# A change to a kernel

A Trainium2 kernel in raw Bass. Each change is traced through the code before it is run; then its result is given, and at the end why.

## The inputs

From the reference program:

~~~python
D_MODEL = 2048
BATCH = 1
SEQ = 256
DEPTH = 2
D_MIX = D_MODEL
ATTN_HEAD_DIM = 64
ATTN_Q_HEADS = (D_MIX // 2) // ATTN_HEAD_DIM
ATTN_KV_HEADS = ATTN_Q_HEADS // 8
ATTN_Q_WIDTH = ATTN_Q_HEADS * ATTN_HEAD_DIM
ATTN_KV_WIDTH = ATTN_KV_HEADS * ATTN_HEAD_DIM
WINDOW = 128
ATTN_BLOCK = WINDOW
ROPE_THETA = 10000.0
HGRN_HEAD_DIM = 128
HGRN_HEADS = (D_MIX // 4) // HGRN_HEAD_DIM
HGRN_WIDTH = HGRN_HEADS * HGRN_HEAD_DIM
MLSTM_HEAD_DIM = 128
MLSTM_HEADS = (D_MIX // 4) // MLSTM_HEAD_DIM
MLSTM_WIDTH = MLSTM_HEADS * MLSTM_HEAD_DIM
MLSTM_CONV = 4
CHUNK = 64
IN_SIZES = (ATTN_Q_WIDTH, ATTN_KV_WIDTH, ATTN_KV_WIDTH,
            HGRN_WIDTH, HGRN_WIDTH, HGRN_WIDTH, HGRN_WIDTH,
            2 * MLSTM_WIDTH, MLSTM_WIDTH, MLSTM_WIDTH, MLSTM_HEADS, MLSTM_HEADS)
IN_DIM = sum(IN_SIZES)
MIX_OUT = ATTN_Q_WIDTH + HGRN_WIDTH + MLSTM_WIDTH
PEER_HEADS = 8
PEER_NKEYS = 128
PEER_EXPERTS = PEER_NKEYS * PEER_NKEYS
PEER_TOPK = 16
PEER_KEY_DIM = 256
TINY = 1e-30
def setup_inputs(seed: int = 0) -> dict:
    key = jax.random.key(seed)
    ks = jax.random.split(key, 17)
    def nrm(k, shape, scale):
        return jax.random.normal(k, shape, jnp.float32) * scale
    return {
        'x': nrm(ks[0], (BATCH, SEQ, D_MODEL), 1.0),
        'norm_mix': 1.0 + nrm(ks[1], (DEPTH, D_MODEL), 0.02),
        'w_in': nrm(ks[2], (DEPTH, D_MODEL, IN_DIM), D_MODEL ** -0.5),
        'w_out': nrm(ks[3], (DEPTH, MIX_OUT, D_MODEL), MIX_OUT ** -0.5),
        'attn_sinks': nrm(ks[4], (DEPTH, ATTN_Q_HEADS), 0.5),
        'hgrn_lb_logits': nrm(ks[5], (DEPTH, HGRN_WIDTH), 0.5),
        'hgrn_out_norm': 1.0 + nrm(ks[6], (DEPTH, HGRN_WIDTH), 0.02),
        'mlstm_conv': nrm(ks[7], (DEPTH, MLSTM_CONV, 2 * MLSTM_WIDTH), MLSTM_CONV ** -0.5),
        'mlstm_i_bias': nrm(ks[8], (DEPTH, MLSTM_HEADS), 0.1),
        'mlstm_f_bias': jnp.linspace(3.0, 6.0, MLSTM_HEADS, dtype=jnp.float32)[None, :]
                        + nrm(ks[9], (DEPTH, MLSTM_HEADS), 0.1),
        'norm_ffn': 1.0 + nrm(ks[10], (DEPTH, D_MODEL), 0.02),
        'peer_query': nrm(ks[11], (DEPTH, D_MODEL, PEER_HEADS * PEER_KEY_DIM), D_MODEL ** -0.5),
        'peer_sub_keys': nrm(ks[12], (DEPTH, 2, PEER_HEADS, PEER_NKEYS, PEER_KEY_DIM // 2),
                             (PEER_KEY_DIM // 2) ** -0.5),
        'peer_u': nrm(ks[13], (DEPTH, PEER_EXPERTS, D_MODEL), D_MODEL ** -0.5),
        'peer_v': nrm(ks[14], (DEPTH, PEER_EXPERTS, D_MODEL), PEER_TOPK ** -0.5),
        'norm_final': 1.0 + nrm(ks[15], (D_MODEL,), 0.02),
    }
def setup_inputs(seed=0):
    import zlib
    import numpy as np
    out = dict(_drawn_inputs(seed))
    spreads = {}
    factors = {'attn_sinks': 4.618,
     'hgrn_out_norm': 3.004,
     'mlstm_i_bias': 22.761,
     'norm_final': 7.534,
     'norm_ffn': 2.808}
    for name, (base, spread) in spreads.items():
        noise = np.random.default_rng([zlib.crc32(name.encode()), seed]).standard_normal(out[name].shape)
        drawn = base * np.exp(spread * noise) if base else spread * noise
        out[name] = jnp.asarray(drawn.astype(out[name].dtype))
    for name, factor in factors.items():
        out[name] = (out[name] * factor).astype(out[name].dtype)
    return out
~~~

## The kernel

This version passes the check below. Parts that the changes do not touch are left out, as marked.

~~~python
from contextlib import ExitStack
import numpy as np
import concourse.bass as bass
from concourse import mybir
ALU = mybir.AluOpType
ACT = mybir.ActivationFunctionType
F32 = mybir.dt.float32
F32R = mybir.dt.float32r
U32 = mybir.dt.uint32
I32 = mybir.dt.int32
AX_X = mybir.AxisListType.X
P = 128
SEQ, D, DEPTH = 256, 2048, 2
NB = SEQ // P
NC = D // P
EPS, NEG, TINY = 1e-6, -1e30, 1e-30
DH, NQ, NKV = 64, 16, 2
NH = 4
CONV = 4
HEADS, NKEYS, TOPK = 8, 128, 16
# ... lines 21 to 26 left out
NS = len(SLABS)
KV = [name for name, _, _ in SLABS].index("kv")
NO = D // 512
QC = NC // 4
IN_PIECES, PIECES = 4 * NS, 4 * (NS + NO)
RAWS, HIS, LOS = 2, 3, 2
QP = 4
QPIECES = HEADS // 2 * QP
QTAKES = HEADS // 2
LEVELS = [64, 32, 16, 8, 4, 2, 1]
NL = len(LEVELS)
LEVEL_STEP = [9] + [10 + i for i in range(1, NL + 1)]
BATCHES = [(1, 0, 4), (1, 4, 4), (1, 8, 4), (1, 12, 4), (0, 0, 8), (0, 8, 8)]
NBATCH = len(BATCHES)
GROUPS = HEADS * NB
RING = 4
VECTOR_ROWS = TOPK // 2
U_ROWS = GROUPS * TOPK + VECTOR_ROWS
V_ROWS = GROUPS * TOPK - VECTOR_ROWS
U_TURNS, V_TURNS = U_ROWS // RING - 1, V_ROWS // RING
# ... lines 47 to 57 stand in the diff
    def put(name, value):
        a, b = CONST[name]
        c[:, a:b] = value
    put("ident", i == j)
    put("causal", i <= j)
    put("levels", np.concatenate([(i // (2 * L) == j // (2 * L)) & (i % (2 * L) < L) & (j % (2 * L) >= L)
                                  for L in LEVELS], axis=1))
    window = np.concatenate([np.where(j > i, 0.0, NEG), np.where(j <= i, 0.0, NEG)], axis=1)
    put("window", window)
# ... lines 67 to 69 left out
    for name, f in (("cos", np.cos), ("sin", np.sin)):
        put(name, f(ang.astype(np.float64)).reshape(NB, P, half).transpose(1, 0, 2).reshape(P, NB * half))
    a, _ = CONST["pick"]
    for h in range(NH):
        c[h, a + h * P:a + (h + 1) * P] = 1.0
    put("iota", np.arange(TOPK)[None, :])
    return c
class Signal:
    def __init__(self, sem, per_layer, start=0):
        self.sem, self.per_layer, self.start = sem, per_layer, start
    def upto(self, layer, n):
        return layer * self.per_layer + (n + self.start)
def trunk(nc, x, norm_mix, w_in, w_out, attn_sinks, hgrn_lb_logits, hgrn_out_norm, mlstm_conv, mlstm_i_bias,
          mlstm_f_bias, norm_ffn, peer_query, peer_sub_keys, peer_u, peer_v, norm_final, consts, out):
    with ExitStack() as ctx:
        def sb(name, shape, dt=F32):
# ... lines 86 to 92 stand in the diff
        raw0 = sb("raw0", [P, QC * 512])
        hi = [sb(f"hi{i}", [P, QC * 512]) for i in range(HIS)]
        lo = [sb(f"lo{i}", [P, QC * 512]) for i in range(LOS)]
        keysT = sb("keysT", [P, 2 * HEADS, NKEYS])
        gain = sb("gain", [P, D])
        work = sb("work", [P, 4 * NC * 256])
# ... lines 99 to 105 stand in the diff
        lb = sb("lb", [P, 2, NH])
        lbt = sb("lbt", [P, 4, NH])
        qp_odd = sb("qp_odd", [P, 2 * SEQ])
        sinks = sb("sinks", [P, 1, NQ])
# ... lines 110 to 128 left out
        pre = sb("pre", [P, NB, TOPK])
# ... lines 130 to 132 left out
        def const(name):
            a, b = CONST[name]
            return cst[:, a:b]
        ident = const("ident")
# ... lines 137 to 150 left out
        vh = keysT[:, 8:16, :].rearrange("p a n -> p (a n)").rearrange("p (b n) -> p b n", b=NB)
        hgain = keysT[:, 0:4, :].rearrange("p a n -> p (a n)").unsqueeze(1)
# ... lines 153 to 166 left out
        weighted = PS[:, 4:8, 0:2 * (P + 1)].rearrange("p k (i n) -> p k i n", i=2)
        urow = [region(i * D, D) for i in range(RING)]
        vrow = [region((RING + i) * D, D) for i in range(RING)]
        raw = [raw0, gain]
        keys = region(0, D).rearrange("p (a n) -> p a n", a=2 * HEADS)
# ... lines 172 to 177 stand in the diff
        topi = tk[:, 32:64].bitcast(U32).rearrange("p (s k) -> p s k", s=2)
        topif = tk[:, 64:96].rearrange("p (s k) -> p s k", s=2)
        sel = tk[:, 96:112].bitcast(U32)
# ... lines 181 to 194 left out
        def pair(j):
            return PS[:, 2 * (j % 2):2 * (j % 2) + 2, :]
# ... lines 197 to 203 left out
        def width(p):
            return QC * (SLABS[p // 4][2] if p < IN_PIECES else 512)
        def mix_tile(f):
            return f % 4, f // 4
# ... lines 208 to 214 stand in the diff
        small_loaded = signal("small_loaded", 4 * 16)
        hgain_loaded = signal("hgain_loaded", 16)
        small_used = signal("small_used", 1, start=1)
        raw_loaded = [signal(f"raw{i}_loaded", (PIECES // RAWS + 2 - i) * 16) for i in range(RAWS)]
        second_loaded = signal("second_loaded", 16)
        hi_ready = signal("hi_ready", PIECES)
# ... lines 221 to 227 stand in the diff
        x0_final = signal("x0_final", 1)
        x1_final = signal("x1_final", NO)
        sumsq_ready = signal("sumsq_ready", 3, start=1)
# ... lines 231 to 237 left out
        setup_turned = signal("setup_turned", 0)
# ... lines 239 to 245 left out
        level_diff = signal("level_diff", NL + 1)
        level_exp = signal("level_exp", NL + 1)
        level_ops = signal("level_ops", NL + 1)
        level_scored = signal("level_scored", NL + 1)
        level_taken = signal("level_taken", NL + 1)
# ... lines 251 to 291 left out
        query_done = signal("query_done", QPIECES, start=1)
        query_taken = signal("query_taken", QTAKES)
        keyed = signal("keyed", HEADS - 1, start=1)
# ... lines 295 to 311 left out
        waits = {e: signal(f"waits_{e}", 0) for e in ("sp", "pe", "dve", "pool")}
        block = ctx.enter_context(nc.Block())
        def stop_until(engine, name, sem, value):
            engine.wait_ge(sem, value)
            engine.sem_inc(waits[name].sem, 1)
        def layer_of(t, l):
# ... lines 318 to 325 stand in the diff
                def load_piece(p):
                    j, q = p // 4, p % 4
                    mat, c0, n = (w_in, SLABS[j][1], SLABS[j][2]) if j < NS else (w_out, (j - NS) * 512, 512)
                    if p >= RAWS:
                        stop_until(sp, "sp", lo_ready.sem, lo_ready.upto(l, p - RAWS + 1))
                    dst = landing(p)[:, 0:QC * n].rearrange("p (c n) -> p c n", c=QC)
                    src = layer_of(mat, l)[:, q * QC * P:(q + 1) * QC * P, :].rearrange("a (c p) n -> p (a c) n", p=P)
                    m = n if j != KV else 2 * P
                    sp.dma_start(dst[:, :, 0:m], src[:, :, c0:c0 + m]).then_inc(second_loaded.sem if p == 1 else raw_loaded[p % RAWS].sem, 16)
                    if j == KV:
                        g = COLS["gates"]
                        sp.dma_start(dst[:, :, m:n], src[:, :, g:g + 2 * NH]).then_inc(raw_loaded[p % RAWS].sem, 16)
                stop_until(sp, "sp", vidx_ready.sem, vidx_ready.upto(l, 0))
# ... lines 339 to 346 stand in the diff
                sp.dma_start(gate_bias[:, :, 0:NH], layer_of(mlstm_i_bias, l).partition_broadcast(P)).then_inc(small_loaded.sem, 16)
                sp.dma_start(gate_bias[:, :, NH:2 * NH], layer_of(mlstm_f_bias, l).partition_broadcast(P)).then_inc(small_loaded.sem, 16)
                sp.dma_start(hgain, layer_of(hgrn_out_norm, l).partition_broadcast(P)).then_inc(hgain_loaded.sem, 16)
                load_piece(2)
                stop_until(sp, "sp", turned.sem, turned.upto(l, 4))
                load_piece(1)
                stop_until(sp, "sp", gain_used.sem, gain_used.upto(l, 1))
                for p in range(3, IN_PIECES + 4):
                    load_piece(p)
                stop_until(sp, "sp", mixed.sem, mixed.upto(l, 2))
                for s in range(2):
                    for h in range(HEADS):
                        sp.dma_start(keys[:, s * HEADS + h, :], layer_of(peer_sub_keys, l)[:, s, h].rearrange("a n d -> (a n) d")
                                     ).then_inc(keys_loaded.sem, 16)
# ... lines 361 to 366 stand in the diff
                        q = (p - IN_PIECES - 4) // 2
                        sp.dma_start(first_raw[:, q * QC:(q + 1) * QC, :], query_columns(0, q)).then_inc(first_loaded[q].sem, 16)
                def load_query(j):
# ... lines 370 to 377 stand in the diff
            for b, n, part in ((0, 2, slice(0, D)), (1, 4, slice(0, D // 2)), (1, 6, slice(D // 2, D))):
                sp.wait_ge(normed.sem, normed.upto(DEPTH, n))
                sp.dma_start(out[0, b * P:(b + 1) * P, part], hn[:, b, part]).then_inc(stored.sem, 16)
            sp.wait_ge(stored.sem, 16 * 3)
        @block.tensor
        def _(pe):
# ... lines 384 to 390 stand in the diff
                    t = pe.transpose(PS[:, 4 + f % 4, i * P:(i + 1) * P], src[:, b, c * P:(c + 1) * P], ident)
                t.then_inc(turned.sem, 1)
            def turn_mix(l, f):
# ... lines 394 to 404 left out
            def project(l, p):
# ... lines 406 to 408 left out
                w = [m[:, 0:QC * n].rearrange("p (c n) -> p c n", c=QC).bitcast(F32R) for m in (hi[p % HIS], lo[p % LOS])]
                h = [m[:].bitcast(F32R) for m in hT]
                dst = pair(j)
                for i in range(QC):
                    c = QC * q + i
# ... lines 414 to 422 left out
                mm.then_inc(pieces_used.sem, 1)
            for l in range(DEPTH):
                def nothing():
                    pass
                def conv_weights():
                    stop_until(pe, "pe", small_loaded.sem, small_loaded.upto(l, 4 * 16))
                    pe.transpose(PS[:, 7, 0:CONV * 2 * NH], conv_rows[:], ident[0:CONV * 2 * NH, 0:CONV * 2 * NH]).then_inc(conv_turned.sem, 1)
                def level(i):
                    if i == NL:
                        pe.wait_ge(level_taken.sem, level_taken.upto(l, NL))
# ... lines 433 to 437 left out
                        pe.wait_ge(level_ops.sem, level_ops.upto(l, NL + 1))
                        for h in range(NH):
                            mm = pe.matmul(PS[:, 6, h * P:(h + 1) * P], kk_w[:, h, 0:P], qa_w[:, h, P:SEQ], start=True, stop=True)
                    else:
# ... lines 442 to 445 left out
                        d = PS[:, 4 + i % 2, :].rearrange("p (b h g u) -> p b h g u", h=NH, b=NB, u=L)
# ... lines 447 to 451 left out
                def gate_turn():
                    pe.wait_ge(gates_nat.sem, gates_nat.upto(l, 1))
                    for k in range(2):
                        for b in range(NB):
                            mm = pe.transpose(PS[0:NH, 7, k * SEQ + b * P:k * SEQ + (b + 1) * P], gnat[:, b, k * NH:(k + 1) * NH], ident)
                    mm.then_inc(gates_turned.sem, 1)
                def turn_q():
                    pe.wait_ge(rot_done.sem, rot_done.upto(l, 1))
                    pe.wait_ge(level_taken.sem, level_taken.upto(l, NL + 1))
                    pe.wait_ge(gate_rows.sem, gate_rows.upto(l, 1))
                    d = bank(4, 4).rearrange("p (j t) -> p j t", j=NQ // 2)
                    for j in range(NQ // 2):
                        for b in range(NB):
                            mm = pe.transpose(d[:, j, b * P:(b + 1) * P], qrot[:, b, j * P:(j + 1) * P], ident)
# ... lines 466 to 499 left out
                def attend(n):
# ... lines 501 to 504 left out
                    for kb in range(b + 1):
                        for r in range(2):
                            mm = pe.matmul(PS[DH * r:DH * r + DH, 4, 0:nh // 2 * P].rearrange("p (j t) -> p j t", t=P),
                                           kvraw[:, kb, v:v + DH], pt[:, :, r, kb, :], start=(kb == 0), stop=(kb == b))
                    mm.then_inc(attended.sem, 1)
                def spread_m():
                    pe.wait_ge(attn_taken.sem, attn_taken.upto(l, NBATCH))
                    a, _ = CONST["pick"]
                    d = bank(4, 2).rearrange("p (h t) -> p h t", h=NH)
                    for h in range(NH):
                        pe.matmul(d[:, h, :], cst[0:NH, a + h * P:a + (h + 1) * P], rows[0:NH, 3, :], start=True, stop=True)
                    for b in range(NB):
                        for k, r in ((0, 2), (1, 4)):
                            mm = pe.transpose(PS[:, 6, (2 * b + k) * NH:(2 * b + k + 1) * NH],
                                              rows[0:NH, r, b * P:(b + 1) * P], ident[0:NH, 0:NH])
                    mm.then_inc(m_spread.sem, 1)
                def m_scores(i):
# ... lines 522 to 524 left out
                    for j in range(2):
                        h = 2 * i + j
                        pe.matmul(PS[:, base + j, 0:SEQ], cout[:, NH + h, 0:P], cout[:, h, :], start=True, stop=True)
                        mm = pe.matmul(PS[:, base + j, SEQ:SEQ + P], cout[:, NH + h, P:SEQ], cout[:, h, P:SEQ], start=True, stop=True)
# ... lines 529 to 538 left out
                def hgrn_attend():
                    pe.wait_ge(m_taken.sem, m_taken.upto(l, 1))
                    for b in range(NB):
                        for h in range(NH):
                            mm = pe.matmul(PS[:, 4 + b, h * P:(h + 1) * P], hsc[:, 2 * b, h, :], vh[:, 0, h * P:(h + 1) * P],
                                           start=True, stop=(b == 0))
                            if b == 1:
                                mm = pe.matmul(PS[:, 4 + b, h * P:(h + 1) * P], hsc[:, 1, h, :], vh[:, 1, h * P:(h + 1) * P],
# ... lines 547 to 556 left out
                for i in range(NL + 1):
                    steps[LEVEL_STEP[i]] = lambda i=i: level(i)
                steps[LEVEL_STEP[NL] + 1] = gate_turn
# ... lines 560 to 576 left out
                steps[IN_PIECES + 1] = lambda: turn_mixed(3)
                if l == 0:
                    for f in range(4):
                        turn_mix(0, f)
# ... lines 581 to 588 stand in the diff
                    project(l, p)
                    steps.get(p, nothing)()
                def turn_block(g, b):
                    for i in range(4):
                        c = 4 * g + i
                        t = pe.transpose(PS[:, slab_bank(g, b), i * P:(i + 1) * P], hn[:, b, c * P:(c + 1) * P], ident)
# ... lines 595 to 608 left out
                for p in range(IN_PIECES, PIECES):
# ... lines 610 to 617 left out
                    steps.get(p, nothing)()
                    if p == IN_PIECES + 5:
                        pe.wait_ge(keys_loaded.sem, keys_loaded.upto(l, 2 * HEADS * 16))
                        for f in range(4):
                            for i in range(4):
                                mm = pe.transpose(PS[:, 4 + f, i * P:(i + 1) * P], keys[:, 4 * f + i, :], ident)
                            mm.then_inc(keys_turned.sem, 1)
                    if p >= PIECES - 4 and p < PIECES - 1:
                        turn_slab(p - (PIECES - 4))
                ht = [m[:].bitcast(F32R) for m in hT]
                q_out = PS[:, 6:8, :].rearrange("p b (m t) -> p (b m) t", m=2)
                first_w = [[m[s][:].rearrange("p (c n) -> p c n", c=NC // 2).bitcast(F32R) for m in (hi, lo)] for s in range(2)]
                def first_block(b, cs, parts):
                    for c in cs:
                        for x, y in parts:
                            mm = pe.matmul(PS[:, 2 + b, 0:256], ht[x][:, c, b * P:(b + 1) * P], first_w[c // (NC // 2)][y][:, c % (NC // 2), :],
                                           start=(c == 0 and (x, y) == (0, 0)), stop=(c == NC - 1 and (x, y) == (1, 0)))
                    return mm
                def turn_first(b):
                    pe.wait_ge(first_natural.sem, first_natural.upto(l, b + 1))
                    for s in range(2):
                        t = pe.transpose(PS[:, 6, s * SEQ + b * P:s * SEQ + (b + 1) * P],
                                         qp_odd[:, (2 * b + s) * P:(2 * b + s + 1) * P], ident)
                    t.then_inc(first_turned.sem, 1)
                def key_first(b):
                    pe.wait_ge(first_taken.sem, first_taken.upto(l, b + 1))
                    pe.wait_ge(top_taken.sem, top_taken.upto(l, b))
                    for s in range(2):
                        mm = pe.matmul(PS[:, 5, (2 * b + s) * P:(2 * b + s + 1) * P], qpT[0][:, s * SEQ + b * P:s * SEQ + (b + 1) * P],
                                       keysT[:, s * HEADS, :], start=True, stop=True)
                    mm.then_inc(first_keyed.sem, 1)
                def query_odd(s):
                    pe.wait_ge(wq_lo_ready.sem, wq_lo_ready.upto(l, 3 + s))
# ... lines 651 to 655 left out
                    mm.then_inc(query_done.sem, 1)
                def query(i, q):
                    pe.wait_ge(wq_lo_ready.sem, wq_lo_ready.upto(l, QP * i + QP + q + 1))
                    w = [m[:].rearrange("p (c n) -> p c n", c=QC).bitcast(F32R) for m in (hi[q % 2], lo[q % 2])]
                    for j in range(QC):
                        c = QC * q + j
# ... lines 662 to 664 left out
                    mm.then_inc(query_done.sem, 1)
# ... lines 666 to 686 left out
                pe.wait_ge(wq_lo_ready.sem, wq_lo_ready.upto(l, 1))
# ... lines 688 to 691 left out
                pe.wait_ge(wq_hi_ready.sem, wq_hi_ready.upto(l, 2))
# ... lines 693 to 695 left out
                pe.wait_ge(wq_lo_ready.sem, wq_lo_ready.upto(l, 2))
# ... lines 697 to 703 left out
                first_block(1, range(2, NC // 2), every).then_inc(query_done.sem, 1)
                pe.wait_ge(turned_dve.sem, turned_dve.upto(l, 16 + NB * NO))
                first_block(1, range(NC // 2, NC), every).then_inc(query_done.sem, 1)
# ... lines 707 to 736 left out
        def _(act):
            def take_tile(n, f, g, b):
                act.wait_ge(turned.sem, n + 1)
                act.activation(hT[0][:, 4 * g:4 * g + 4, b * P:(b + 1) * P].bitcast(F32R),
                               bank(4 + f % 4).rearrange("p (c t) -> p c t", c=4), ACT.Copy).then_inc(turned_act.sem, 1)
# ... lines 742 to 744 left out
            def round_piece(l, p):
                act.wait_ge(*landed(l, p))
                if p >= HIS:
                    act.wait_ge(pieces_used.sem, pieces_used.upto(l, p - HIS + 1))
                elif p == 0:
                    act.wait_ge(query_done.sem, query_done.upto(l, 0))
# ... lines 751 to 762 left out
            for l in range(DEPTH):
# ... lines 764 to 768 left out
                def drain(j):
                    round_to(4 * j + 6)
                    act.wait_ge(pieces_used.sem, pieces_used.upto(l, 4 * (j + 1)))
# ... lines 772 to 807 left out
                def batch_exps(n):
# ... lines 809 to 820 left out
                    act.activation(probsT, bank(4, 2), ACT.Copy).then_inc(probs_taken.sem, 1)
# ... lines 822 to 830 left out
                for i in range(5, NL + 1):
# ... lines 832 to 843 left out
                act.activation(kT.rearrange("p k t -> p (k t)"), bank(4), ACT.Copy).then_inc(qk_taken_act.sem, 1)
# ... lines 845 to 861 left out
                def take_mixed(g):
                    act.wait_ge(pieces_used.sem, pieces_used.upto(l, IN_PIECES - 3 + g))
                    if g == 0:
                        act.wait_ge(attn_taken.sem, attn_taken.upto(l, NBATCH))
                    for b in range(NB):
                        if g < 2:
                            act.activation(hT[0][:, 4 * g:4 * g + 4, b * P:(b + 1) * P].bitcast(F32R),
                                           hn[:, b, 512 * g:512 * (g + 1)].rearrange("p (c t) -> p c t", c=4), ACT.Copy
# ... lines 870 to 886 left out
                for f in range(4):
                    act.wait_ge(keys_turned.sem, keys_turned.upto(l, f + 1))
                    act.activation(keysT[:, 4 * f:4 * f + 4, :].rearrange("p a n -> p (a n)"), bank(4 + f), ACT.Copy
                                   ).then_inc(keys_taken.sem, 1)
                def round_first(j):
                    r, s = j // 2, j % 2
                    if r == 0:
                        for q in range(2 * s, 2 * s + 2):
                            act.wait_ge(first_loaded[q].sem, first_loaded[q].upto(l, 16))
                        act.wait_ge(pieces_used.sem, pieces_used.upto(l, PIECES - 2 + s))
                    else:
                        act.wait_ge(query_done.sem, query_done.upto(l, j - 1))
# ... lines 899 to 907 stand in the diff
                def square(o):
                    act.wait_ge(out_taken.sem, out_taken.upto(l, o + 1))
                    for b in range(NB):
                        square_block(o, b)
                def take_block(g, b):
                    act.wait_ge(turned.sem, turned.upto(l, 12 + NB * g + b + 1))
                    act.activation(hT[0][:, 4 * g:4 * g + 4, b * P:(b + 1) * P].bitcast(F32R),
                                   bank(slab_bank(g, b)).rearrange("p (c t) -> p c t", c=4), ACT.Copy).then_inc(turned_act.sem, 1)
                def take_slab(g):
                    act.wait_ge(pieces_used.sem, pieces_used.upto(l, PIECES - 3 + g))
                    for b in range(NB):
                        take_block(g, b)
                def take_natural(b):
                    act.activation(qp_odd[:, b * SEQ:(b + 1) * SEQ], PS[:, 2 + b, 0:SEQ], ACT.Copy).then_inc(first_natural.sem, 1)
                def take_first(b):
                    act.wait_ge(first_turned.sem, first_turned.upto(l, b + 1))
                    q, t = (x.rearrange("p (s t) -> p s t", s=2)[:, :, b * P:(b + 1) * P] for x in (qpT[0], bank(6)))
                    act.activation(q, t, ACT.Copy).then_inc(first_taken.sem, 1)
# ... lines 926 to 929 left out
                round_to(PIECES)
# ... lines 931 to 935 left out
                act.wait_ge(pieces_used.sem, pieces_used.upto(l, PIECES))
# ... lines 937 to 946 left out
                act.wait_ge(query_done.sem, query_done.upto(l, 2))
# ... lines 948 to 952 left out
                def take_odd():
                    act.wait_ge(query_done.sem, query_done.upto(l, 4))
                    act.activation(qpT[1], bank(7), ACT.Copy).then_inc(query_taken.sem, 1)
                def take_query(i):
                    act.wait_ge(query_done.sem, query_done.upto(l, QP * i + 2 * QP))
                    act.activation(qpT[0], bank(6), ACT.Copy)
                    act.activation(qpT[1], bank(7), ACT.Copy).then_inc(query_taken.sem, 1)
# ... lines 960 to 965 left out
                def diagonals(h, b, ks, last=False):
# ... lines 967 to 969 left out
                    for k in ks:
                        n = k // 2 if last else k
                        act.wait_ge(v_free.sem, v_free.upto(l, g * TOPK + n - RING + 1))
                        act.activation(diag[:, n % RING, :], ident, ACT.Copy, scale=act_k[:, b, k:k + 1]).then_inc(diag_ready.sem, 1)
# ... lines 974 to 992 left out
                    diagonals(h, 1, range(12, TOPK))
                    gelu(h + 1, 0)
                gate_exp(0, 0)
# ... lines 996 to 1002 stand in the diff
                diagonals(HEADS - 1, 0, range(8))
                if l + 1 < DEPTH:
                    round_piece(l + 1, 0)
                diagonals(HEADS - 1, 0, range(8, TOPK))
                gelu(HEADS - 1, 1)
                diagonals(HEADS - 1, 1, range(0, 8, 2), last=True)
# ... lines 1009 to 1013 left out
                diagonals(HEADS - 1, 1, range(8, TOPK, 2), last=True)
                if l + 1 < DEPTH:
# ... lines 1016 to 1023 left out
                if l + 1 < DEPTH:
# ... lines 1025 to 1027 left out
        def _(pool):
            tables = {"u": peer_u.rearrange("l e d -> (l e) d"), "v": peer_v.rearrange("l e d -> (l e) d")}
            for l in range(DEPTH):
# ... lines 1031 to 1055 left out
                stop_until(pool, "pool", wq_lo_ready.sem, wq_lo_ready.upto(l, QP))
# ... lines 1057 to 1070 left out
                with pool.Fori(0, HEADS - 1) as h:
# ... lines 1072 to 1080 left out
        def _(dve):
            def bc(ap, shape):
                return ap.to_broadcast(shape)
            for s in (u_free, v_free, gain_used, wq_lo_ready, small_used, top_taken, vidx_ready, sum_taken):
# ... lines 1085 to 1087 left out
            dve.wait_ge(const_loaded.sem, 32)
            dve.drain()
            dve.wait_ge(setup_turned.sem, 1)
            z = lb_all[:, 0]
            dve.tensor_copy(z.rearrange("p l h -> p (l h)"), PS[:, 7, 0:DEPTH * NH])
# ... lines 1093 to 1095 left out
            for i in range(DEPTH):
                dve.tensor_tensor(z[:, i, :], z[:, i, :], lbt[:, 0, :], ALU.subtract)
# ... lines 1098 to 1103 left out
            for i in range(DEPTH):
# ... lines 1105 to 1108 left out
            dve.tensor_tensor(z[:, 0, :], lbt[:, 2, :], lbt[:, 2, :], ALU.subtract)
            dve.tensor_tensor(z[:, 1, :], lbt[:, 0, :], lbt[:, 2, :], ALU.subtract)
# ... lines 1111 to 1133 left out
            def take_tile(n, f, g, b):
                hi_part, lo_part = (h[:, 4 * g:4 * g + 4, b * P:(b + 1) * P] for h in hT)
                dve.wait_ge(turned_act.sem, n + 1)
                dve.tensor_tensor(lo_part.bitcast(F32R), bank(4 + f % 4).rearrange("p (c t) -> p c t", c=4), hi_part, ALU.subtract).then_inc(turned_dve.sem, 1)
# ... lines 1138 to 1140 left out
            def split_piece(l, p):
                dve.wait_ge(hi_ready.sem, hi_ready.upto(l, p + 1))
                if p >= LOS:
                    dve.wait_ge(pieces_used.sem, pieces_used.upto(l, p - LOS + 1))
                dve.tensor_tensor(lo[p % LOS][:, 0:width(p)].bitcast(F32R), landing(p)[:, 0:width(p)], hi[p % HIS][:, 0:width(p)],
                                  ALU.subtract).then_inc(lo_ready.sem, 1)
# ... lines 1147 to 1157 left out
            for l in range(DEPTH):
                done = [1 if l == 0 else 2]
                def split_to(n):
                    for p in range(done[0], n):
# ... lines 1162 to 1169 stand in the diff
                dve.memset(hsc, 0.0)
                dve.wait_ge(conv_turned.sem, conv_turned.upto(l, 1))
                dve.tensor_copy(conv_w[:].rearrange("p j m -> p (j m)"), PS[:, 7, 0:CONV * 2 * NH]).then_inc(conv_ready.sem, 1)
# ... lines 1173 to 1196 left out
                def difference(i):
                    w = wts[i % 2]
                    if i < NL:
# ... lines 1200 to 1202 left out
                        dve.tensor_tensor(wl, m, cl, ALU.subtract)
                        d = dve.tensor_tensor(wr, cr, m, ALU.subtract)
                    else:
                        d = dve.tensor_tensor(w[:, :, 0:P], bc(cum[:, :, P - 1:P], [P, NH, P]), cum[:, :, 0:P], ALU.subtract)
                    d.then_inc(level_diff.sem, 1)
                def weigh(i):
                    dve.wait_ge(level_exp.sem, level_exp.upto(l, i + 1))
                    if i > 0:
                        dve.wait_ge(level_scored.sem, level_scored.upto(l, min(i, NL)))
                    w = wts[i % 2]
                    if i < NL:
# ... lines 1214 to 1220 left out
                def take_level(i):
                    stop_until(dve, "dve", level_scored.sem, level_scored.upto(l, i + 1))
                    o = hsc[:, 0:2].rearrange("p b h t -> p (b h t)")
                    if i < NL:
                        a, L = CONST["levels"][0] + i * P, LEVELS[i]
                        n = P // (2 * L)
                        m = cst[:, a:a + P].rearrange("p (g u) -> p g u", u=2 * L)[:, :, L:2 * L]
                        m = m.bitcast(I32).unsqueeze(1).to_broadcast([P, NB * NH, n, L])
                        o = o.rearrange("p (x g u) -> p x g u", x=NB * NH, u=2 * L)[:, :, :, L:2 * L]
                        d = PS[:, 4 + i % 2, :].rearrange("p (x g u) -> p x g u", x=NB * NH, u=L)
                    else:
                        m = ident.bitcast(I32).unsqueeze(1).to_broadcast([P, NB * NH, P])
# ... lines 1233 to 1235 left out
                    if i == NL:
                        dve.tensor_copy(hsc[:, 2], PS[:, 6, :].rearrange("p (h t) -> p h t", h=NH))
# ... lines 1238 to 1243 left out
                for i in range(NL + 1):
                    weigh(i)
                    if i < NL:
# ... lines 1247 to 1256 left out
                def rotate(x1, x2, r1, r2, n, tmp, pieces=0):
                    cos, sin = (bc(c, [P, NB, n, 32]) for c in cs)
# ... lines 1259 to 1340 left out
                def take_attended(n):
# ... lines 1342 to 1344 left out
                    dve.tensor_copy(hn[:, b, h0 * DH:(h0 + nh) * DH], PS[:, 4, 0:nh * DH]).then_inc(attn_taken.sem, 1)
# ... lines 1346 to 1375 left out
                for h in range(NH):
                    dve.tensor_scalar(mw[:, h, 0:SEQ], mb[:, h, :], acol[:, 0, 0, h:h + 1], 0.0, ALU.subtract, ALU.max)
                    dve.tensor_scalar(mw[:, h, SEQ:SEQ + P], mb[:, h, P:SEQ], acol[:, 1, 0, h:h + 1], 0.0, ALU.subtract, ALU.max)
                dve.drain().then_inc(m_exp_in.sem, 1)
                dve.wait_ge(m_exp_out.sem, m_exp_out.upto(l, 1))
                for a in (0, SEQ):
                    dve.tensor_tensor(mw[:, :, a:a + P], mw[:, :, a:a + P], bc(const("causal").unsqueeze(1), [P, NH, P]), ALU.mult)
                dve.drain()
                for i in range(2):
# ... lines 1385 to 1387 left out
                    for j in range(2):
                        dve.scalar_tensor_tensor(out=mp[:, 2 * i + j, :], in0=PS[:, base + j, 0:SEQ + P], scalar=P ** -0.5,
# ... lines 1390 to 1415 left out
                def take_mixed(g):
                    for b in range(NB):
                        if g < 2:
                            hi_part, lo_part = (h[:, 4 * g:4 * g + 4, b * P:(b + 1) * P] for h in hT)
                            dve.wait_ge(turned_act.sem, turned_act.upto(l, 8 + NB * g + b + 1))
                            dve.tensor_tensor(lo_part.bitcast(F32R), hn[:, b, 512 * g:512 * (g + 1)].rearrange("p (c t) -> p c t", c=4),
                                              hi_part, ALU.subtract).then_inc(turned_dve.sem, 1)
# ... lines 1423 to 1429 left out
                dve.tensor_tensor(yh.rearrange("p b (h n) -> p b h n", h=NH), PS[:, 4:6, :].rearrange("p b (h n) -> p b h n", h=NH),
# ... lines 1431 to 1444 left out
                def split_first(j):
                    r, s = j // 2, j % 2
                    dve.wait_ge(wq_hi_ready.sem, wq_hi_ready.upto(l, j + 1))
                    if r == 0:
                        dve.wait_ge(pieces_used.sem, pieces_used.upto(l, PIECES - 1 + s))
                    lo_part, hi_part = (m[s][:].rearrange("p (c n) -> p c n", c=NC // 2) for m in (lo, hi))
                    dve.tensor_tensor(lo_part.bitcast(F32R), first_raw[:, s * NC // 2:(s + 1) * NC // 2, 256 * r:256 * (r + 1)],
# ... lines 1452 to 1458 stand in the diff
                    dve.tensor_tensor(xs[:, :, cols], xs[:, :, cols], pair(NS + o), ALU.add).then_inc(out_taken.sem, 1)
                    dve.drain()
                    dve.wait_ge(gain_loaded.sem, gain_loaded.upto(l, 32))
# ... lines 1462 to 1468 left out
                def take_block(g, b):
                    hi_part, lo_part = (h[:, 4 * g:4 * g + 4, b * P:(b + 1) * P] for h in hT)
                    dve.wait_ge(turned_act.sem, turned_act.upto(l, 16 + NB * g + b + 1))
                    dve.tensor_tensor(lo_part.bitcast(F32R), bank(slab_bank(g, b)).rearrange("p (c t) -> p c t", c=4), hi_part,
                                      ALU.subtract).then_inc(turned_dve.sem, 1)
# ... lines 1474 to 1479 left out
                split_to(PIECES - 1)
                take_slab(0)
                split_to(PIECES)
# ... lines 1483 to 1485 left out
                dve.wait_ge(pieces_used.sem, pieces_used.upto(l, PIECES))
# ... lines 1487 to 1506 left out
                def top_keys(b, s):
                    top16(topv[:, s, :], topi[:, s, :], PS[:, 5, (2 * b + s) * P:(2 * b + s + 1) * P], left[:, s, :])
# ... lines 1509 to 1525 left out
                def choose_halves(h, b):
# ... lines 1527 to 1531 left out
                    for s in range(2):
                        dve.tensor_tensor(hot[:, s], bc(selhlf[:, s, :].unsqueeze(2), k3),
                                          bc(const("iota").unsqueeze(1), k3), ALU.is_equal)
# ... lines 1535 to 1724 left out
~~~

## The check

Each version is built for the chip and then run in the instruction-level simulator with its race detector on. The run must end, and the outputs must be finite and agree with the reference within bounds. A version can fail by a data race, a semaphore race, a deadlock, NaN or inf, wrong values, a read of memory that it has not written, or a refusal by the build. The simulator fills memory that was never written with NaN and refuses most reads of bytes that still belong to an earlier tile.

## Change 1, to the kernel above

~~~diff
--- before.py
+++ after.py
@@ -47,11 +47,12 @@
 LAST_V = (GROUPS - 1) * TOPK
 CONST = {}
 _at = 0
-for _name, _n in (("ident", P), ("causal", P), ("levels", NL * P), ("window", 2 * P), ("cos", NB * 32),
-                  ("sin", NB * 32), ("pick", NH * P), ("iota", TOPK)):
+for _name, _n in (("ident", P), ("iota", TOPK), ("causal", P), ("levels", NL * P), ("window", 2 * P), ("cos", NB * 32),
+                  ("sin", NB * 32), ("pick", NH * P)):
     CONST[_name] = (_at, _at + _n)
     _at += _n
 NCONST = _at
+KEPT = P + TOPK
 def constants():
     c = np.zeros((P, NCONST), np.float32)
     i, j = np.arange(P)[:, None], np.arange(P)[None, :]
@@ -86,7 +87,7 @@
             return ctx.enter_context(nc.sbuf_tensor(name, shape, dt))
         def signal(name, per_layer, start=0):
             return Signal(ctx.enter_context(nc.semaphore(name)), per_layer, start)
-        cst = sb("cst", [P, NCONST])
+        cst = sb("cst", [P, KEPT + QC * 512])
         xs = sb("xs", [P, NB, D])
         hn = sb("hn", [P, NB, D])
         hT = [sb(f"hT_{part}", [P, NC, SEQ]) for part in ("hi", "lo")]
@@ -99,7 +100,7 @@
         PS = ctx.enter_context(nc.psum_tensor("PS", [P, 8, 512], F32))
         ones = sb("ones", [P, P])
         diag = sb("diag", [P, RING, P])
-        lb_rows = sb("lb_rows", [DEPTH * NH, P])
+        lb_rows = keysT[0:DEPTH * NH, 2 * HEADS - 1, :]
         conv_rows = sb("conv_rows", [CONV * 2 * NH, P])
         conv_w = sb("conv_w", [P, CONV, 2 * NH])
         lb_all = sb("lb_all", [P, 2, DEPTH, NH])
@@ -172,6 +173,9 @@
         ffn_gain = region(D, D)
         squares = region(2 * D, 2 * D).rearrange("p (b n) -> p b n", b=NB)
         first_raw = region(RING * D, QP * D).rearrange("p (c n) -> p c n", c=NC)
+        query_raw = {QP + 1: cst[:, KEPT:KEPT + QC * 512]}
+        def query_landing(j):
+            return query_raw.get(j, raw0[:])
         qpT = [gain[:, 0:2 * SEQ], qp_odd[:]]
         tk = gain[:, 512:2048]
         topv = tk[:, 0:32].rearrange("p (s k) -> p s k", s=2)
@@ -208,7 +212,7 @@
         def bank(i, n=1):
             return PS[:, i:i + n, :].rearrange("p b n -> p (b n)")
         const_loaded = signal("const_loaded", 0)
-        consts_loaded = signal("consts_loaded", 0)
+        consts_loaded = signal("consts_loaded", 16)
         x_loaded = [signal(f"x_loaded{b}", 0) for b in range(NB)]
         gain_loaded = signal("gain_loaded", 2 * 16)
         gain_used = signal("gain_used", 1, start=1)
@@ -221,7 +225,8 @@
         lo_ready = signal("lo_ready", PIECES)
         pieces_used = signal("pieces_used", PIECES, start=1)
         first_loaded = [signal(f"first_loaded{q}", 16) for q in range(QP)]
-        wq_loaded = signal("wq_loaded", (QPIECES - QP) * 16)
+        wq_loaded = signal("wq_loaded", (QPIECES - QP - 1) * 16)
+        early_loaded = signal("early_loaded", 16)
         wq_hi_ready = signal("wq_hi_ready", QPIECES)
         wq_lo_ready = signal("wq_lo_ready", QPIECES, start=1)
         keys_loaded = signal("keys_loaded", 2 * HEADS * 16)
@@ -318,8 +323,8 @@
             return t[l:l + 1]
         @block.sync
         def _(sp):
-            sp.dma_start(lb_rows[:], hgrn_lb_logits.rearrange("l (h p) -> (l h) p", p=P)).then_inc(const_loaded.sem, 16)
-            sp.dma_start(cst[:, 0:P], consts[:, 0:P]).then_inc(const_loaded.sem, 16)
+            sp.dma_start(lb_rows, hgrn_lb_logits.rearrange("l (h p) -> (l h) p", p=P)).then_inc(const_loaded.sem, 16)
+            sp.dma_start(cst[:, 0:KEPT], consts[:, 0:KEPT]).then_inc(const_loaded.sem, 16)
             for b in range(NB):
                 sp.dma_start(xs[:, b, :], x[0, b * P:(b + 1) * P, :]).then_inc(x_loaded[b].sem, 16)
             for l in range(DEPTH):
@@ -339,8 +344,7 @@
                 sp.dma_start(gain[:].unsqueeze(1), layer_of(norm_mix, l).partition_broadcast(P)).then_inc(gain_loaded.sem, 16)
                 stop_until(sp, "sp", wq_lo_ready.sem, wq_lo_ready.upto(l, 0))
                 load_piece(0)
-                if l == 0:
-                    sp.dma_start(cst[:, P:], consts[:, P:]).then_inc(consts_loaded.sem, 16)
+                sp.dma_start(cst[:, KEPT:NCONST], consts[:, KEPT:]).then_inc(consts_loaded.sem, 16)
                 stop_until(sp, "sp", small_used.sem, small_used.upto(l, 0))
                 sp.dma_start(conv_rows[:], layer_of(mlstm_conv, l).rearrange("a j (m p) -> (a j m) p", p=P)).then_inc(small_loaded.sem, 16)
                 sp.dma_start(sinks[:], layer_of(attn_sinks, l).partition_broadcast(P)).then_inc(small_loaded.sem, 16)
@@ -361,6 +365,7 @@
                 sp.dma_start(ffn_gain.unsqueeze(1), layer_of(norm_ffn, l).partition_broadcast(P)).then_inc(gain_loaded.sem, 16)
                 def query_columns(g, q):
                     return layer_of(peer_query, l)[:, q * QC * P:(q + 1) * QC * P, g * 512:(g + 1) * 512].rearrange("a (c p) n -> p (a c) n", p=P)
+                sp.dma_start(query_landing(QP + 1).rearrange("p (c n) -> p c n", c=QC), query_columns(1, 1)).then_inc(early_loaded.sem, 16)
                 for p in range(IN_PIECES + 4, PIECES):
                     load_piece(p)
                     if p % 2 == 1 and p < IN_PIECES + 4 + 2 * QP:
@@ -370,8 +375,8 @@
                     sp.dma_start(raw0[:].rearrange("p (c n) -> p c n", c=QC), query_columns(j // QP, j % QP)).then_inc(wq_loaded.sem, 16)
                 stop_until(sp, "sp", lo_ready.sem, lo_ready.upto(l, PIECES - 1))
                 load_query(QP)
-                for j in range(QP + 1, QPIECES):
-                    stop_until(sp, "sp", wq_lo_ready.sem, wq_lo_ready.upto(l, j))
+                for j in range(QP + 2, QPIECES):
+                    stop_until(sp, "sp", wq_lo_ready.sem, wq_lo_ready.upto(l, QP + 1 if j == QP + 2 else j))
                     load_query(j)
             stop_until(sp, "sp", vidx_ready.sem, vidx_ready.upto(DEPTH, 0))
             sp.dma_start(gain[:], norm_final.partition_broadcast(P)).then_inc(gain_loaded.sem, 16)
@@ -384,7 +389,7 @@
             for s in (pieces_used, query_done, keyed):
                 pe.sem_inc(s.sem, s.start)
             pe.wait_ge(const_loaded.sem, 32)
-            pe.transpose(PS[:, 7, 0:DEPTH * NH], lb_rows[:], ident[0:DEPTH * NH, 0:DEPTH * NH]).then_inc(setup_turned.sem, 1)
+            pe.transpose(PS[:, 7, 0:DEPTH * NH], lb_rows, ident[0:DEPTH * NH, 0:DEPTH * NH]).then_inc(setup_turned.sem, 1)
             def transposed(f, src, g, b):
                 for i in range(4):
                     c = 4 * g + i
@@ -581,8 +586,7 @@
                 for f in range(4, 8):
                     turn_mix(l, f)
                 pe.wait_ge(turned_dve.sem, turned_dve.upto(l, 8))
-                if l == 0:
-                    pe.wait_ge(consts_loaded.sem, 16)
+                pe.wait_ge(consts_loaded.sem, consts_loaded.upto(l, 16))
                 for p in range(IN_PIECES):
                     if p % 4 == 0 and p >= 8:
                         pe.wait_ge(drained.sem, drained.upto(l, p // 4 - 1))
@@ -899,9 +903,13 @@
                     act.activation(hi[s][:].rearrange("p (c n) -> p c n", c=NC // 2).bitcast(F32R),
                                    first_raw[:, s * NC // 2:(s + 1) * NC // 2, 256 * r:256 * (r + 1)], ACT.Copy).then_inc(wq_hi_ready.sem, 1)
                 def round_query(i, q):
-                    act.wait_ge(wq_loaded.sem, wq_loaded.upto(l, 16 * (QP * i + q + 1)))
-                    act.wait_ge(query_done.sem, query_done.upto(l, QP * i + QP + q - 1))
-                    act.activation(hi[q % 2][:].bitcast(F32R), raw0[:], ACT.Copy).then_inc(wq_hi_ready.sem, 1)
+                    j = QP * i + QP + q
+                    if j in query_raw:
+                        act.wait_ge(early_loaded.sem, early_loaded.upto(l, 16))
+                    else:
+                        act.wait_ge(wq_loaded.sem, wq_loaded.upto(l, 16 * (1 if j == QP else j - QP)))
+                    act.wait_ge(query_done.sem, query_done.upto(l, j - 1))
+                    act.activation(hi[q % 2][:].bitcast(F32R), query_landing(j), ACT.Copy).then_inc(wq_hi_ready.sem, 1)
                 def square_block(o, b):
                     return act.activation(squares[:, b, o * 512:(o + 1) * 512], xs[:, b, o * 512:(o + 1) * 512], ACT.Square,
                                           accum_out=ssq[:, b, o:o + 1])
@@ -996,7 +1004,7 @@
                 take_odd()
                 gate_exp(0, 1)
                 gelu(0, 0)
-                with act.Fori(0, HEADS // 2 - 1) as i:
+                for i in range(HEADS // 2 - 1):
                     for r in range(2):
                         act_head(2 * i + r, r, i)
                 act_head(HEADS - 2, 0)
@@ -1162,8 +1170,7 @@
                         split_piece(l, p)
                     done[0] = max(done[0], n)
                 split_to(3)
-                if l == 0:
-                    dve.wait_ge(consts_loaded.sem, 16)
+                dve.wait_ge(consts_loaded.sem, consts_loaded.upto(l, 16))
                 dve.wait_ge(small_loaded.sem, small_loaded.upto(l, 4 * 16))
                 dve.tensor_scalar(sinks8[:], sinks[:, 0, :], DH ** 0.5, None, ALU.mult)
                 dve.tensor_copy(lb[:], lb_all[:, :, l:l + 1, :].rearrange("p k a h -> p k (a h)"))
@@ -1452,7 +1459,7 @@
                                       hi_part, ALU.subtract).then_inc(wq_lo_ready.sem, 1)
                 def split_query(i, q):
                     dve.wait_ge(wq_hi_ready.sem, wq_hi_ready.upto(l, QP * i + QP + q + 1))
-                    dve.tensor_tensor(lo[q % 2][:].bitcast(F32R), raw0[:], hi[q % 2][:], ALU.subtract).then_inc(wq_lo_ready.sem, 1)
+                    dve.tensor_tensor(lo[q % 2][:].bitcast(F32R), query_landing(QP * i + QP + q), hi[q % 2][:], ALU.subtract).then_inc(wq_lo_ready.sem, 1)
                 def take_out(o):
                     cols = slice(o * 512, (o + 1) * 512)
                     dve.wait_ge(pieces_used.sem, pieces_used.upto(l, 4 * (NS + o + 1)))
~~~

### Trace

1. Hunks in order.
- CONST order: "iota" moves behind "ident"; `KEPT = P + TOPK`.
- `cst` becomes `[P, KEPT + QC * 512]`.
- `lb_rows` becomes a view of `keysT`, row 15, partitions 0-7.
- `query_raw` maps piece 5 to `cst[:, KEPT:...]`; `query_landing` gives `raw0` otherwise.
- `consts_loaded` gets 16 per layer; `wq_loaded` 11*16; `early_loaded` is new.
- SP: first constant DMA covers 0:KEPT; the rest is loaded in each layer; piece 5 is loaded early; `load_query` skips 5.
- PE: the `lb_rows` operand, and a per-layer constants wait.
- ACT: `round_query` chooses source and semaphore; `act.Fori` becomes a Python loop.
- DVE: a per-layer constants wait; `split_query` reads `query_landing`.

2. Sizes. The constants are 128+16+128+896+256+64+64+512 = 2064 columns; KEPT is 144, so the tail is 1920. `cst` has 144+2048 = 2192 columns, 128 more than before, which is 512 B per partition. The old `lb_rows` of 128 floats reserved 512 B. Net growth is zero. `cst[:, KEPT:NCONST]` matches `consts[:, KEPT:]` at 1920 columns, and the piece view is 4*512 = 2048 columns ending at 2192. Columns 2064-2191 are read only as query data, after the query DMA.

3. `lb_rows`. The DMA writes [8,128] into `keysT[0:8, 15, :]`, and the source `(l h) p` is [8,128]. `keysT` is allocated before the view is made. PE reads it after `pe.wait_ge(const_loaded.sem, 32)`, which needs both 16s. Could a later user overwrite it first? Row 15 lies inside `vh` (rows 8-15); `hgain` is rows 0-3. The writer of `vh` is left out. If it is DVE, it follows `dve.wait_ge(setup_turned.sem, 1)`. If it is the printed ACT drain, it follows `pieces_used`, incremented by a matmul later than this transpose, and the Trainium skill states that matmuls complete in program order. The later `keysT` fill waits on `keys_turned`. Both visible routes close it.

4. `iota`. It is now in columns 128-143, loaded with `const_loaded`. DVE begins with `dve.wait_ge(const_loaded.sem, 32)` and reads it in `choose_halves`. Later DMAs to `cst` start at column 144, so `ident` and `iota` stay valid for diagonals, transposes and the one-hot compare.

5. Does the early query load overwrite constants still in use? The DMA of `query_columns(1, 1)` is issued after `stop_until(sp, "sp", mixed.sem, mixed.upto(l, 2))`. The readers of the tail:
- `levels` on DVE in `take_level`, before attention, since `turn_q` waits `level_taken` NL+1;
- cos and sin in `rotate`, whose end `turn_q` awaits through `rot_done`;
- window before `attn_taken`, which `spread_m` awaits;
- pick on PE in `spread_m`, followed by `m_spread`;
- causal on DVE before `mp`, hence before `hgrn_attend`, which waits `m_taken`.

The exact increments of `mixed` are left out, as are the window reads. In printed DVE order, the causal multiply and score taking precede the `yh` result made from `hgrn_attend`. The name and its count of 2, which also gates overwriting `work` with keys, place it at the end of mixing. No printed tail read follows. This ordering rests partly on unseen lines but nothing printed contradicts it.

6. Does the layer 1 constant reload overwrite query piece 5? Before it SP waits `wq_lo_ready.upto(1, 0)`: per layer 16, start 1, so 17. That is all 16 splits of layer 0. The split of piece 5 waited `wq_hi_ready` upto 6, so ACT had read piece 5 and DVE had too. The reload lands after both reads. Closed.

7. Constant waits. Layer 0 needs 16, layer 1 needs 32. PE waits before `project(l, 0)`; DVE before its level work. Could the second DMA satisfy the first wait? No: it follows `wq_lo_ready` 17, reached only after PE and DVE passed their layer 0 waits. Could the new wait block SP? SP issues the reload after `load_piece(0)` with no dependence on PE's layer 1 projections, and before the small loads which DVE already awaited. No cycle. PE's earlier layer 1 turns use `ident` only.

8. `early_loaded`. Layer 0 increments once by 16 and layer 1 reaches 32; `round_query` waits exactly those. The layer 1 early load follows `mixed` of layer 1, after layer 0's wait was passed. Closed.

9. `wq_loaded` counts. The load order is 4, 6, 7, ..., 15, eleven loads, 176 per layer. ACT waits 16*1 for j=4; for 6, 16*2; for 7, 16*3; for 15, 16*11 = 176. Piece 5 does not touch this semaphore. Each matches.

10. `raw0` reuse. Load 4 waits `lo_ready` upto PIECES-1, so even piece PIECES-2 has been split. Load 6 waits `wq_lo_ready.upto(l, 5)`: splits 0-4 done, hence piece 4 out of `raw0` on both engines. Load 7 waits 7: piece 6 done. Load 15 waits 15: piece 14 done. Only one `wq_loaded` DMA is in flight at a time, so the skill's warning about two DMAs sharing a semaphore is met. SP issues one stop fewer per layer; no printed line waits on the `waits` counter.

11. ACT and the hi/lo slots. `j = QP*i + QP + q` with i=0, q=1 gives 5. `query_done` wait is j-1 as before: 3 at j=4, 4 at j=5, 14 at j=15, so `hi[q % 2]` reuse is unchanged. SBUF float32 in, F32R out over 2048 columns each: legal for ACT and DVE. Unrolling gives i = 0,1,2 as integers; `j in query_raw` then works, and `act_head(HEADS - 2, 0)` already takes integers. Whether the old back edge also ordered something on ACT cannot be seen, as the body is left out.

12. DVE. `query_landing(QP * i + QP + q)` must see integer i for piece 5. The calls of `split_query` are in lines left out. With a register i the dictionary lookup would be refused or would pick `raw0`, making a wrong low part. The diff turns only the ACT loop into Python, which suits a DVE body that is already unrolled, but no printed line proves it. This question stays open without evidence of a fault.

13. Weighing. Sizes, semaphore counts, slot reuse and both reuses of `cst` close. The riskiest access is the early DMA into the constants' tail, closed by `mixed.upto(l, 2)`; its return is closed by `wq_lo_ready.upto(l, 0)`. The remaining doubts are a register index in the unseen DVE loop and an unseen late constant reader. The forecast is a pass.

Verdict before the run: it passes the check (chance of passing: 77 in 100).

### Result

The version passed the check. It also gave the right result on a Trainium2 chip.

## Why change 1 passed

A near version was refused by the build:

~~~text
AssertionError: ran out of SBUF while allocating tensor pre (dt.float32[128, 2, 16]); need 128B, have 0B (base=229344, top=229344)
  line 1733, in kernel: trunk(nc, *args, out)
  line 130, in trunk: pre = sb("pre", [P, NB, TOPK])
  line 87, in sb: return ctx.enter_context(nc.sbuf_tensor(name, shape, dt))
~~~

From that version to this one (the hunks that bear on the fault; 3 others are left out):

~~~diff
--- before.py
+++ after.py
@@ -101,5 +101,5 @@
         ones = sb("ones", [P, P])
         diag = sb("diag", [P, RING, P])
-        lb_rows = sb("lb_rows", [DEPTH * NH, P])
+        lb_rows = keysT[0:DEPTH * NH, 2 * HEADS - 1, :]
         conv_rows = sb("conv_rows", [CONV * 2 * NH, P])
         conv_w = sb("conv_w", [P, CONV, 2 * NH])
@@ -174,5 +174,5 @@
         squares = region(2 * D, 2 * D).rearrange("p (b n) -> p b n", b=NB)
         first_raw = region(RING * D, QP * D).rearrange("p (c n) -> p c n", c=NC)
-        query_raw = {QP + 1: cst[:, KEPT:KEPT + QC * 512], QP + 2: hi[2][:]}
+        query_raw = {QP + 1: cst[:, KEPT:KEPT + QC * 512]}
         def query_landing(j):
             return query_raw.get(j, raw0[:])
@@ -226,6 +226,6 @@
         pieces_used = signal("pieces_used", PIECES, start=1)
         first_loaded = [signal(f"first_loaded{q}", 16) for q in range(QP)]
-        wq_loaded = signal("wq_loaded", (QPIECES - QP - 2) * 16)
-        early_loaded = [signal(f"early_loaded{i}", 16) for i in range(2)]
+        wq_loaded = signal("wq_loaded", (QPIECES - QP - 1) * 16)
+        early_loaded = signal("early_loaded", 16)
         wq_hi_ready = signal("wq_hi_ready", QPIECES)
         wq_lo_ready = signal("wq_lo_ready", QPIECES, start=1)
@@ -324,5 +324,5 @@
         @block.sync
         def _(sp):
-            sp.dma_start(lb_rows[:], hgrn_lb_logits.rearrange("l (h p) -> (l h) p", p=P)).then_inc(const_loaded.sem, 16)
+            sp.dma_start(lb_rows, hgrn_lb_logits.rearrange("l (h p) -> (l h) p", p=P)).then_inc(const_loaded.sem, 16)
             sp.dma_start(cst[:, 0:KEPT], consts[:, 0:KEPT]).then_inc(const_loaded.sem, 16)
             for b in range(NB):
@@ -393,5 +390,5 @@
                 pe.sem_inc(s.sem, s.start)
             pe.wait_ge(const_loaded.sem, 32)
-            pe.transpose(PS[:, 7, 0:DEPTH * NH], lb_rows[:], ident[0:DEPTH * NH, 0:DEPTH * NH]).then_inc(setup_turned.sem, 1)
+            pe.transpose(PS[:, 7, 0:DEPTH * NH], lb_rows, ident[0:DEPTH * NH, 0:DEPTH * NH]).then_inc(setup_turned.sem, 1)
             def transposed(f, src, g, b):
                 for i in range(4):
~~~

The tightest place is SBUF space. The constants total 2064 columns, while `cst = sb("cst", [P, KEPT + QC * 512])` is 144 + 2048 = 2192 columns: 128 floats, or 512 B per partition, more. The change pays for this with `lb_rows = keysT[0:DEPTH * NH, 2 * HEADS - 1, :]`, which drops a tensor of 128 floats per row, also 512 B, so the total does not grow.

The near version kept `lb_rows = sb("lb_rows", [DEPTH * NH, P])`. Its message reports `pre` needing 128 B with 0 B left, base and top both 229344. `pre` is [128, 2, 16] floats, so 2*16*4 = 128 B. Of the printed lines that differ, only that allocation changes SBUF use: `hi[2][:]` is a view and the split of `early_loaded` adds a semaphore. The deciding rule is that a small tensor's bytes are reserved on all partitions, which the code's shapes, the refusal and the later pass bear out together.

The borrowed row is read by the setup transpose after `const_loaded` reaches 32. In `cst`, the early load follows `mixed.upto(l, 2)`, and the constants' reload follows `wq_lo_ready.upto(l, 0)`, which is 17 in layer 1, after all 16 splits of layer 0.

The trace in hindsight. Step 2 decided it: 512 B gained in `cst`, 512 B released by `lb_rows`, net zero, which is what separates this version from the refused one. The recounts hold: 17 for the reload, 11 `wq_loaded` loads and 176 per layer, waits of 16 for piece 4 and 32 for piece 6.

Four steps rested on left-out lines: step 3 on the writer of `vh`, step 5 on the increments of `mixed` and the window reads, step 11 on the body of the unrolled ACT loop, step 12 on the calls of `split_query`. The pass, with the right result on the chip, settles that none of these doubts broke the tested run; the omitted lines themselves remain unseen.

To carry over. When a change enlarges one SBUF tensor in a nearly full kernel, add up its bytes against what the same change frees, counting a tensor of few partitions as its full row bytes on every partition; then check that the owner's earlier reads of the borrowed bytes come before the borrower writes them, and that the borrowed bytes are read before their owner next writes them.
